# Deferred evacuation of the last projection half before the S5 readout, with a new argument on the shared `half` helper and a longer PE warm-up

A Trainium2 kernel in Tile, reviewed for correctness before it was run.

## The reference

~~~python
import math
import jax
import jax.numpy as jnp
from jax import lax
import numpy as np
D_MODEL = 1024
BATCH = 1
SEQ = 1024
DEPTH = 1
GRID_W = 64
CTX_LEN = 256
S5_WIDTH = 512
S5_GROUP_CH = 16
S5_GROUPS = S5_WIDTH // S5_GROUP_CH
S5_STATE = 64
DT_MIN = 1e-3
DT_MAX = 1e-1
CONV_WIDTH = 512
CONV_K = 3
N_EXPERT_GROUPS = 4
EXPERTS_PER_GROUP = 8
N_EXPERTS = N_EXPERT_GROUPS * EXPERTS_PER_GROUP
EXPERT_FF = 512
TOP_K_IN_GROUP = 2
EXPERT_BLOCK = 128
IN_PROJ_WIDTH = S5_WIDTH + 3 * CONV_WIDTH + 2 * D_MODEL
ALPHA = (2.0 * DEPTH) ** 0.25
BETA = (8.0 * DEPTH) ** -0.25
LN_EPS = 1e-6
POS_BASE = 10000.0
kernel_name = 'hybrid_s5_shortconv_hmoe_prefix_block'
def _layer_norm(x, gain=None, bias=None):
    xf = x.astype(jnp.float32)
    mu = xf.mean(-1, keepdims=True)
    var = jnp.square(xf - mu).mean(-1, keepdims=True)
    y = (xf - mu) * lax.rsqrt(var + LN_EPS)
    if gain is not None:
        y = y * gain.astype(jnp.float32) + bias.astype(jnp.float32)
    return y.astype(x.dtype)
def _modulate(xn, shift, scale):
    return xn * (1.0 + scale) + shift
def _sincos_2d(rows, cols, dim):
    q = dim // 4
    omega = 1.0 / (POS_BASE ** (jnp.arange(q, dtype=jnp.float32) / q))
    r = jnp.arange(rows, dtype=jnp.float32)[:, None] * omega
    cl = jnp.arange(cols, dtype=jnp.float32)[:, None] * omega
    r_emb = jnp.concatenate([jnp.sin(r), jnp.cos(r)], -1)
    c_emb = jnp.concatenate([jnp.sin(cl), jnp.cos(cl)], -1)
    emb = jnp.concatenate([jnp.broadcast_to(r_emb[:, None, :], (rows, cols, 2 * q)),
                           jnp.broadcast_to(c_emb[None, :, :], (rows, cols, 2 * q))], -1)
    return emb.reshape(rows * cols, dim)
def _ssm_combine(e1, e2):
    a1r, a1i, b1r, b1i = e1
    a2r, a2i, b2r, b2i = e2
    return (a1r * a2r - a1i * a2i, a1r * a2i + a1i * a2r,
            a2r * b1r - a2i * b1i + b2r, a2r * b1i + a2i * b1r + b2i)
def _s5_groups(u):
    b, l, _ = u.shape
    return u.reshape(b, l, S5_GROUPS, S5_GROUP_CH).astype(jnp.float32)
def _s5_dir(lp, d):
    return (lp['s5_log_dt_' + d], lp['s5_a_re_' + d], lp['s5_a_im_' + d],
            lp['s5_b_re_' + d], lp['s5_b_im_' + d])
def _s5_states(ug, log_dt, a_re, a_im, b_re, b_im, s0, reverse):
    f32 = jnp.float32
    dt = jnp.exp(log_dt.astype(f32))[:, None]
    a_re = a_re.astype(f32)
    a_im = a_im.astype(f32)
    mag = jnp.exp(dt * a_re)
    ab_re = mag * jnp.cos(dt * a_im)
    ab_im = mag * jnp.sin(dt * a_im)
    den = a_re * a_re + a_im * a_im
    x_re = ab_re - 1.0
    f_re = (x_re * a_re + ab_im * a_im) / den
    f_im = (ab_im * a_re - x_re * a_im) / den
    b_re = b_re.astype(f32)
    b_im = b_im.astype(f32)
    bb_re = f_re[..., None] * b_re - f_im[..., None] * b_im
    bb_im = f_re[..., None] * b_im + f_im[..., None] * b_re
    bu_re = jnp.einsum('blgc,gnc->blgn', ug, bb_re)
    bu_im = jnp.einsum('blgc,gnc->blgn', ug, bb_im)
    if s0 is not None:
        s0_re, s0_im = s0
        edge = -1 if reverse else 0
        bu_re = bu_re.at[:, edge].add(ab_re * s0_re - ab_im * s0_im)
        bu_im = bu_im.at[:, edge].add(ab_re * s0_im + ab_im * s0_re)
    l = ug.shape[1]
    a_seq_re = jnp.broadcast_to(ab_re, (1, l) + ab_re.shape)
    a_seq_im = jnp.broadcast_to(ab_im, (1, l) + ab_im.shape)
    _, _, s_re, s_im = lax.associative_scan(_ssm_combine, (a_seq_re, a_seq_im, bu_re, bu_im),
                                            reverse=reverse, axis=1)
    return s_re, s_im
def _edge_state(s_re, s_im, reverse):
    e = 0 if reverse else -1
    return (s_re[:, e], s_im[:, e])
def _s5_readout(s_re, s_im, c_re, c_im):
    return (jnp.einsum('blgn,gcn->blgc', s_re, c_re.astype(jnp.float32))
            - jnp.einsum('blgn,gcn->blgc', s_im, c_im.astype(jnp.float32)))
def _short_conv(v, w, row_w):
    b, l, ch = v.shape
    seg = l if row_w is None else row_w
    vr = v.reshape(b * (l // seg), seg, ch)
    vp = jnp.pad(vr, ((0, 0), (1, 1), (0, 0)))
    out = w[0] * vp[:, :-2] + w[1] * vp[:, 1:-1] + w[2] * vp[:, 2:]
    return out.reshape(b, l, ch)
def _token_mixer(h, lp, row_w, s0_f, s0_b):
    b, l, _ = h.shape
    proj = h @ lp['w_in']
    o1 = S5_WIDTH
    o2 = o1 + CONV_WIDTH
    o3 = o2 + CONV_WIDTH
    o4 = o3 + CONV_WIDTH
    o5 = o4 + D_MODEL
    u_a, z_b, gate_b, gate_c = proj[..., :o1], proj[..., o1:o2], proj[..., o2:o3], proj[..., o3:o4]
    merge_a, merge_b = proj[..., o4:o5], proj[..., o5:]
    ug = _s5_groups(u_a)
    sf_re, sf_im = _s5_states(ug, *_s5_dir(lp, 'f'), s0_f, False)
    y_a = _s5_readout(sf_re, sf_im, lp['s5_c_re_f'], lp['s5_c_im_f'])
    fin_f = _edge_state(sf_re, sf_im, False)
    sb_re, sb_im = _s5_states(ug, *_s5_dir(lp, 'b'), s0_b, True)
    y_a = y_a + _s5_readout(sb_re, sb_im, lp['s5_c_re_b'], lp['s5_c_im_b'])
    fin_b = _edge_state(sb_re, sb_im, True)
    y_a = (y_a + lp['s5_d'].astype(jnp.float32) * ug).reshape(b, l, S5_WIDTH).astype(h.dtype)
    ya = jax.nn.gelu(y_a)
    out_a = (ya @ lp['s5_w_glu_val']) * jax.nn.sigmoid(ya @ lp['s5_w_glu_gate'])
    v = _short_conv(gate_c * z_b, lp['conv_w'], row_w)
    out_b = (gate_b * v) @ lp['conv_w_out']
    merged = jax.nn.sigmoid(merge_a) * out_a + jax.nn.sigmoid(merge_b) * out_b
    return merged @ lp['w_o'], fin_f, fin_b
def _routed_experts(hf, e_idx, w_gate, w_up, w_down):
    t, k = e_idx.shape
    d = hf.shape[-1]
    n_exp = w_gate.shape[0]
    n_assign = t * k
    flat_e = e_idx.reshape(n_assign)
    order = jnp.argsort(flat_e)
    sorted_e = flat_e[order]
    counts = jnp.zeros((n_exp,), jnp.int32).at[flat_e].add(1)
    padded = (counts + EXPERT_BLOCK - 1) // EXPERT_BLOCK * EXPERT_BLOCK
    pad_end = jnp.cumsum(padded)
    pad_start = pad_end - padded
    start = jnp.cumsum(counts) - counts
    dest = pad_start[sorted_e] + jnp.arange(n_assign, dtype=jnp.int32) - start[sorted_e]
    n_blocks = (n_assign + EXPERT_BLOCK - 1) // EXPERT_BLOCK + n_exp
    n_rows = n_blocks * EXPERT_BLOCK
    src_tok = jnp.full((n_rows,), t, jnp.int32).at[dest].set(order // k)
    h_pad = jnp.concatenate([hf, jnp.zeros((1, d), hf.dtype)], 0)
    xb = h_pad[src_tok].reshape(n_blocks, EXPERT_BLOCK, d)
    block_e = jnp.minimum(jnp.searchsorted(pad_end, jnp.arange(n_blocks, dtype=jnp.int32) * EXPERT_BLOCK,
                                           side='right'), n_exp - 1)
    def _expert_block(args):
        xblk, e = args
        hid = jax.nn.silu(xblk @ w_gate[e]) * (xblk @ w_up[e])
        return hid @ w_down[e]
    yb = lax.map(_expert_block, (xb, block_e)).reshape(n_rows, d)
    dest_of_assign = jnp.zeros((n_assign,), jnp.int32).at[order].set(dest)
    return yb[dest_of_assign].reshape(t, k, d)
def _hier_moe(h, lp):
    b, l, d = h.shape
    f32 = jnp.float32
    hf = h.reshape(b * l, d)
    g_logits = (hf @ lp['router_w_group']).astype(f32) + lp['router_b_group'].astype(f32)
    g_prob = jax.nn.softmax(g_logits, axis=-1)
    g_idx = jnp.argmax(g_logits, axis=-1).astype(jnp.int32)
    p_group = jnp.take_along_axis(g_prob, g_idx[:, None], axis=-1)
    e_logits = ((hf @ lp['router_w_expert']).astype(f32) + lp['router_b_expert'].astype(f32)
                ).reshape(-1, N_EXPERT_GROUPS, EXPERTS_PER_GROUP)
    e_sel = jnp.take_along_axis(e_logits, g_idx[:, None, None], axis=1)[:, 0]
    e_prob = jax.nn.softmax(e_sel, axis=-1)
    top_p, top_i = lax.top_k(e_prob, TOP_K_IN_GROUP)
    weights = p_group * top_p / top_p.sum(-1, keepdims=True)
    e_idx = g_idx[:, None] * EXPERTS_PER_GROUP + top_i.astype(jnp.int32)
    y = _routed_experts(hf, e_idx, lp['exp_w_gate'], lp['exp_w_up'], lp['exp_w_down'])
    out = jnp.einsum('tkd,tk->td', y.astype(f32), weights)
    return out.astype(h.dtype).reshape(b, l, d)
def setup_inputs(seed: int = 0) -> dict:
    key = jax.random.key(seed)
    ks = iter(jax.random.split(key, 48))
    f32 = jnp.float32
    def nrm(shape, scale):
        return jax.random.normal(next(ks), shape, f32) * scale
    def s5_dir():
        log_dt = jax.random.uniform(next(ks), (DEPTH, S5_GROUPS), f32, math.log(DT_MIN), math.log(DT_MAX))
        a_re = -0.5 + nrm((DEPTH, S5_GROUPS, S5_STATE), 0.01)
        a_im = math.pi * jnp.arange(S5_STATE, dtype=f32) + nrm((DEPTH, S5_GROUPS, S5_STATE), 0.01)
        b_re = nrm((DEPTH, S5_GROUPS, S5_STATE, S5_GROUP_CH), (2 * S5_GROUP_CH) ** -0.5)
        b_im = nrm((DEPTH, S5_GROUPS, S5_STATE, S5_GROUP_CH), (2 * S5_GROUP_CH) ** -0.5)
        c_re = nrm((DEPTH, S5_GROUPS, S5_GROUP_CH, S5_STATE), 0.5)
        c_im = nrm((DEPTH, S5_GROUPS, S5_GROUP_CH, S5_STATE), 0.5)
        return log_dt, a_re, a_im, b_re, b_im, c_re, c_im
    x = nrm((BATCH, SEQ, D_MODEL), 1.0)
    c = nrm((BATCH, D_MODEL), 1.0)
    ctx = nrm((BATCH, CTX_LEN, D_MODEL), 1.0)
    c_ctx = nrm((D_MODEL,), 1.0)
    w_ada = nrm((DEPTH, D_MODEL, 6 * D_MODEL), 0.5 * D_MODEL ** -0.5)
    b_ada = nrm((DEPTH, 6 * D_MODEL), 0.02)
    w_in = nrm((DEPTH, D_MODEL, IN_PROJ_WIDTH), D_MODEL ** -0.5)
    f_par = s5_dir()
    b_par = s5_dir()
    s5_d = nrm((DEPTH, S5_GROUPS, S5_GROUP_CH), 1.0)
    s5_w_glu_val = nrm((DEPTH, S5_WIDTH, D_MODEL), BETA * S5_WIDTH ** -0.5)
    s5_w_glu_gate = nrm((DEPTH, S5_WIDTH, D_MODEL), S5_WIDTH ** -0.5)
    conv_w = nrm((DEPTH, CONV_K, CONV_WIDTH), CONV_K ** -0.5)
    conv_w_out = nrm((DEPTH, CONV_WIDTH, D_MODEL), BETA * CONV_WIDTH ** -0.5)
    w_o = nrm((DEPTH, D_MODEL, D_MODEL), BETA * D_MODEL ** -0.5)
    ln1_g = 1.0 + nrm((DEPTH, D_MODEL), 0.02)
    ln1_b = nrm((DEPTH, D_MODEL), 0.02)
    router_w_group = nrm((DEPTH, D_MODEL, N_EXPERT_GROUPS), D_MODEL ** -0.5)
    router_b_group = nrm((DEPTH, N_EXPERT_GROUPS), 0.01)
    router_w_expert = nrm((DEPTH, D_MODEL, N_EXPERTS), D_MODEL ** -0.5)
    router_b_expert = nrm((DEPTH, N_EXPERTS), 0.01)
    exp_w_gate = nrm((DEPTH, N_EXPERTS, D_MODEL, EXPERT_FF), D_MODEL ** -0.5)
    exp_w_up = nrm((DEPTH, N_EXPERTS, D_MODEL, EXPERT_FF), D_MODEL ** -0.5)
    exp_w_down = nrm((DEPTH, N_EXPERTS, EXPERT_FF, D_MODEL), BETA * EXPERT_FF ** -0.5)
    ln2_g = 1.0 + nrm((DEPTH, D_MODEL), 0.02)
    ln2_b = nrm((DEPTH, D_MODEL), 0.02)
    return {
        'x': x, 'c': c, 'ctx': ctx, 'c_ctx': c_ctx,
        'w_ada': w_ada, 'b_ada': b_ada, 'w_in': w_in,
        's5_log_dt_f': f_par[0], 's5_a_re_f': f_par[1], 's5_a_im_f': f_par[2],
        's5_b_re_f': f_par[3], 's5_b_im_f': f_par[4], 's5_c_re_f': f_par[5], 's5_c_im_f': f_par[6],
        's5_log_dt_b': b_par[0], 's5_a_re_b': b_par[1], 's5_a_im_b': b_par[2],
        's5_b_re_b': b_par[3], 's5_b_im_b': b_par[4], 's5_c_re_b': b_par[5], 's5_c_im_b': b_par[6],
        's5_d': s5_d, 's5_w_glu_val': s5_w_glu_val, 's5_w_glu_gate': s5_w_glu_gate,
        'conv_w': conv_w, 'conv_w_out': conv_w_out, 'w_o': w_o,
        'ln1_g': ln1_g, 'ln1_b': ln1_b,
        'router_w_group': router_w_group, 'router_b_group': router_b_group,
        'router_w_expert': router_w_expert, 'router_b_expert': router_b_expert,
        'exp_w_gate': exp_w_gate, 'exp_w_up': exp_w_up, 'exp_w_down': exp_w_down,
        'ln2_g': ln2_g, 'ln2_b': ln2_b,
    }
def reference(x, c, ctx, c_ctx, w_ada, b_ada, w_in,
              s5_log_dt_f, s5_a_re_f, s5_a_im_f, s5_b_re_f, s5_b_im_f, s5_c_re_f, s5_c_im_f,
              s5_log_dt_b, s5_a_re_b, s5_a_im_b, s5_b_re_b, s5_b_im_b, s5_c_re_b, s5_c_im_b,
              s5_d, s5_w_glu_val, s5_w_glu_gate, conv_w, conv_w_out, w_o, ln1_g, ln1_b,
              router_w_group, router_b_group, router_w_expert, router_b_expert,
              exp_w_gate, exp_w_up, exp_w_down, ln2_g, ln2_b):
    stacked = dict(
        w_ada=w_ada, b_ada=b_ada, w_in=w_in,
        s5_log_dt_f=s5_log_dt_f, s5_a_re_f=s5_a_re_f, s5_a_im_f=s5_a_im_f, s5_b_re_f=s5_b_re_f,
        s5_b_im_f=s5_b_im_f, s5_c_re_f=s5_c_re_f, s5_c_im_f=s5_c_im_f,
        s5_log_dt_b=s5_log_dt_b, s5_a_re_b=s5_a_re_b, s5_a_im_b=s5_a_im_b, s5_b_re_b=s5_b_re_b,
        s5_b_im_b=s5_b_im_b, s5_c_re_b=s5_c_re_b, s5_c_im_b=s5_c_im_b,
        s5_d=s5_d, s5_w_glu_val=s5_w_glu_val, s5_w_glu_gate=s5_w_glu_gate,
        conv_w=conv_w, conv_w_out=conv_w_out, w_o=w_o, ln1_g=ln1_g, ln1_b=ln1_b,
        router_w_group=router_w_group, router_b_group=router_b_group,
        router_w_expert=router_w_expert, router_b_expert=router_b_expert,
        exp_w_gate=exp_w_gate, exp_w_up=exp_w_up, exp_w_down=exp_w_down,
        ln2_g=ln2_g, ln2_b=ln2_b)
    rows = x.shape[1] // GRID_W
    x = x + _sincos_2d(rows, GRID_W, x.shape[-1]).astype(x.dtype)
    for layer in range(DEPTH):
        lp = {name: arr[layer] for name, arr in stacked.items()}
        mod_lat = jax.nn.silu(c) @ lp['w_ada'] + lp['b_ada']
        mod_ctx = jax.nn.silu(c_ctx) @ lp['w_ada'] + lp['b_ada']
        sh1, sc1, g1, sh2, sc2, g2 = jnp.split(mod_lat[:, None, :], 6, axis=-1)
        csh1, csc1, cg1, csh2, csc2, cg2 = jnp.split(mod_ctx, 6, axis=-1)
        h_ctx = _modulate(_layer_norm(ctx), csh1, csc1)
        if layer == DEPTH - 1:
            ug_ctx = _s5_groups(h_ctx @ lp['w_in'][:, :S5_WIDTH])
            s0_f = _edge_state(*_s5_states(ug_ctx, *_s5_dir(lp, 'f'), None, False), False)
            s0_b = _edge_state(*_s5_states(ug_ctx, *_s5_dir(lp, 'b'), None, True), True)
        else:
            mix_ctx, s0_f, s0_b = _token_mixer(h_ctx, lp, None, None, None)
            ctx = _layer_norm(ALPHA * ctx + cg1 * mix_ctx, lp['ln1_g'], lp['ln1_b'])
            h2_ctx = _modulate(_layer_norm(ctx), csh2, csc2)
            ctx = _layer_norm(ALPHA * ctx + cg2 * _hier_moe(h2_ctx, lp), lp['ln2_g'], lp['ln2_b'])
        h = _modulate(_layer_norm(x), sh1, sc1)
        mix, _, _ = _token_mixer(h, lp, GRID_W, s0_f, s0_b)
        x = _layer_norm(ALPHA * x + g1 * mix, lp['ln1_g'], lp['ln1_b'])
        h2 = _modulate(_layer_norm(x), sh2, sc2)
        x = _layer_norm(ALPHA * x + g2 * _hier_moe(h2, lp), lp['ln2_g'], lp['ln2_b'])
    return x
_drawn_inputs = setup_inputs
def setup_inputs(seed=0):
    import zlib
    import numpy as np
    out = dict(_drawn_inputs(seed))
    spreads = {}
    factors = {'ctx': 64.0,
     'c_ctx': 64.0,
     'b_ada': 5.313,
     's5_log_dt_f': 60.472,
     's5_a_re_f': 64.0,
     's5_a_im_f': 48.952,
     's5_b_re_f': 64.0,
     's5_b_im_f': 60.136,
     's5_c_re_f': 64.0,
     's5_c_im_f': 63.68,
     's5_log_dt_b': 62.208,
     's5_a_re_b': 64.0,
     's5_a_im_b': 44.816,
     's5_b_re_b': 64.0,
     's5_b_im_b': 57.2,
     's5_c_re_b': 62.944,
     's5_c_im_b': 61.168,
     's5_d': 3.354,
     's5_w_glu_gate': 6.749,
     'ln1_g': 9.187,
     'router_b_group': 64.0,
     'router_b_expert': 64.0,
     'ln2_g': 7.215,
     'ln2_b': 7.311,
     'ln1_b': 7.981,
     'router_w_group': 3.687,
     'router_w_expert': 3.584,
     'exp_w_gate': 3.408,
     'exp_w_up': 3.186,
     'exp_w_down': 3.208}
    for name, (base, spread) in spreads.items():
        noise = np.random.default_rng([zlib.crc32(name.encode()), seed]).standard_normal(out[name].shape)
        drawn = base * np.exp(spread * noise) if base else spread * noise
        out[name] = jnp.asarray(drawn.astype(out[name].dtype))
    for name, factor in factors.items():
        out[name] = (out[name] * factor).astype(out[name].dtype)
    return out
~~~

## The kernel before

This version passed the check below.

Parts that the change does not touch are left out, as marked.

~~~python
import math
from itertools import count
from contextlib import ExitStack
import concourse.bass as bass
import concourse.tile as tile
from concourse import mybir
from concourse.masks import make_identity
from concourse._compat import with_exitstack
F32 = mybir.dt.float32
F32R = mybir.dt.float32r
BF16 = mybir.dt.bfloat16
I32 = mybir.dt.int32
AF = mybir.ActivationFunctionType
ALU = mybir.AluOpType
AX = mybir.AxisListType
PSUM = bass.MemoryType.PSUM
DRAM = bass.MemoryType.DRAM
P = 128
T = 1024
D = 1024
NT = T // P
NK = D // P
NE = 32
FF = 512
NPAIR = 16
CH = 8
NJ = T // CH
NJC = 32
ALPHA = 2.0 ** 0.25
EPS = 1e-6
SLOTS = 128
NB = 8
BIG = 128.0
HUGE = 1e30
MAGIC = 12582912.0
# ... lines 36 to 43 left out
def block_kernel(ctx: ExitStack, tc: tile.TileContext, I, out):
    nc = tc.nc
    V, S, G, PE = nc.vector, nc.scalar, nc.gpsimd, nc.tensor
    def pool(stack, name, bufs=1, **kw):
        return stack.enter_context(tc.tile_pool(name=name, bufs=bufs, reuse_waits="tile", **kw))
# ... lines 49 to 51 left out
    def dram(name, shape, dtype=F32):
        return scratch.tile(shape, dtype, tag=name, name=name)
    def sb(pl, name, shape, dtype=F32, **kw):
        return pl.tile(shape, dtype, tag=kw.pop("tag", name), name=name, **kw)
# ... lines 56 to 79 left out
    def mm3(ps, a, b, first, last):
        PE.matmul(ps, a[0], b[0], start=first, stop=False)
        PE.matmul(ps, a[0], b[1], start=False, stop=False)
        PE.matmul(ps, a[1], b[0], start=False, stop=last)
    def warm(ps, us):
        for _ in range(round(us / 0.425)):
            PE.matmul(ps[:, 0:256], ident, ident.unsqueeze(1).to_broadcast([P, 2, P]), start=True, stop=True)
# ... lines 87 to 116 left out
    MARK = object()
# ... lines 118 to 254 left out
    GN, DN = 6, 4
    RW, XT, XN, MR = {}, {}, {}, {}
    SEQ = [0, 1, 2, ("c", 0), ("c", 1), 3, 4, 5, 6, 7]
    def load_x(x):
        if x < len(SEQ):
            k = SEQ[x]
            XT[x] = sb(lp, "xt", [P, D], bufs=4)
            ld(XT[x], I["x"][k] if type(k) is int else I["ctx"][k[1]])
    def load_g(g):
        RW["g", g] = sb(rawp, "raw", [P, 2, NK, P], bufs=GN)
# ... lines 265 to 272 left out
    ROW = {}
    def ada_pe(g):
        w = RW.pop(("g", g))
        pr = sb(ps1, "pu", [P, 512], bufs=2)
        for k in range(NK):
# ... lines 278 to 285 left out
    def ada_dve(d):
        w = RW.pop(("d", d))
        acc = sb(rawp, "acc", [P, 2, P], bufs=DN)
        for k in range(NK):
            for v in range(2):
# ... lines 291 to 294 left out
                yield
        ACC.append(acc)
    def ada_sum(d):
        for v in range(2):
            PE.matmul(mt_ps[:, 2 * GN + d, v:v + 1], ACC[d][:, v], ones, start=True, stop=True)
    ACC = []
    PP = {}
    def pos_pe(x):
        if x < len(SEQ) and type(SEQ[x]) is int:
            PP[x] = sb(ps1, "pp", [P, 512], bufs=2)
            PE.matmul(PP[x], sel[:, SEQ[x], :], cemb, start=True, stop=True)
    def pos_pool(x):
        if x < len(SEQ) and type(SEQ[x]) is int:
            G.tensor_tensor(XT[x][:, 0:512], XT[x][:, 0:512], posr, op=ALU.add)
    def ln_a(x):
# ... lines 310 to 312 left out
        if x in PP:
            V.tensor_add(xt[:, 512:1024], xt[:, 512:1024], PP.pop(x))
            ld(xs_d[SEQ[x]], xt)
        MR[x] = ln_stats(lp, xt)
    def ln_n(x):
        if x < len(SEQ):
            XN[x] = sb(lp, "xn", [P, D], bufs=3)
            V.tensor_scalar(XN[x], XT.pop(x), *MR.pop(x), op0=ALU.subtract, op1=ALU.mult)
    TM = {}
    TP = {}
    def ln_p(x):
        if x < len(SEQ):
            xn = XN.pop(x)
            for q in range(2):
                TP[x, q] = sb(ps1, "tp", [P, 4, P], bufs=3)
                if q == 0 and x in (0, 2, 5):
                    warm(TP[x, q].rearrange("p a b -> p (a b)"), (0.85, 0, 2.1, 0, 0, 1.3)[x])
                for z in range(4):
                    PE.transpose(TP[x, q][:, z, :], xn[:, (4 * q + z) * P:(4 * q + z + 1) * P], ident)
    def ln_m(x):
        if x < len(SEQ):
            which = 0 if type(SEQ[x]) is int else 1
            for q in range(2):
                pt = TP.pop((x, q))
                TM[x, q] = sb(lp, "tm", [P, 4, P], bufs=3)
                for z in range(4):
# ... lines 339 to 344 left out
    def ln_h(x, q, eng):
        if x >= len(SEQ):
            return
        k = SEQ[x]
        off = k * P if type(k) is int else CO + k[1] * P
        tm = TM.pop((x, q))
        a, b = hh[:, 4 * q:4 * q + 4, off:off + P], hl[:, 4 * q:4 * q + 4, off:off + P]
        V.tensor_copy(a, tm)
# ... lines 353 to 355 left out
    def split_u(i, eng):
        split(wuh[:, 2 * i:2 * i + 2], wul[:, 2 * i:2 * i + 2], RW.pop(("u", i)), eng)
    def gemm_x(i, mid=None):
        pu = sb(ps1, "pu", [P, 512], bufs=2)
        if mid:
            warm(pu, 1.3)
        for k in range(NK):
            if mid and k == 4:
# ... lines 364 to 366 left out
    UT, UC = {}, {}
# ... lines 368 to 388 left out
    UNITS = [("m", 0), ("m", 1), ("m", 2)]
# ... lines 390 to 392 left out
    COL = {"z": 0, "b": 4, "c": 8, "m": 12}
    UW, WS = {}, {}
# ... lines 395 to 398 left out
    def split_unit(i, eng=G):
        if i < len(UNITS):
            WS[i] = sb(wq, "wh", [P, NK, P], F32R), sb(wq, "wl", [P, NK, P], F32R)
            split(*WS[i], UW.pop(i), eng)
    CO = T - 2 * P
    small = prep_small(lp, sa, sbm)
# ... lines 405 to 410 left out
    def weave2(*gens):
        live = list(gens)
        while live:
            for g in list(live):
                if next(g, live) is live:
                    live.remove(g)
    load_g(0)
# ... lines 418 to 437 left out
    def take(g, n):
        for _ in range(n):
            if next(g, MARK) is MARK:
                return
            yield
# ... lines 443 to 486 left out
    gemm_x(0, lambda: ln_t(1))
    ln_a(2)
    ln_h(1, 0, V)
    ln_h(1, 1, V)
    ln_n(2)
    for x, k in enumerate(SEQ):
        load_x(x + 5)
        if x:
            ln_t(x + 1)
            if type(k) is int:
                gemm_x(k)
        pos_pool(x + 4)
        ln_a(x + 3)
        if x:
            ln_h(x + 1, 0, V)
            ln_n(x + 2)
            ln_h(x + 1, 1, G)
        for _ in take(small, (12, 0, 1, 1, 1, 1, 1, 2, 40, 0)[x]):
            pass
        for f, m in plan.get(k, ()):
            f(m)
        pos_pe(x + 4)
        if k == 6:
            se.close()
            gp = ExitStack()
            rawq = pool(gp, "rawq", 4, side="right")
            wq = pool(gp, "wq", 2, side="right")
            for i in range(2):
                load_unit(i)
            split_unit(0, V)
    st1.close()
    sgp = pool(gp, "sgp", 3, side="right")
    acp = pool(gp, "acp", 1, side="right")
    tps = ExitStack()
    pst = pool(tps, "pst", 4, space=PSUM)
    gps = ExitStack()
    psg = pool(gps, "psg", 2, space=PSUM)
    def half_mm(i, n):
        pg = sb(psg, f"g{n}", [P, 512])
        wh, wl = WS[i]
        for k in range(NK):
            mm3(pg, (wh[:, k, :], wl[:, k, :]), (hh[:, k, n * 512:(n + 1) * 512], hl[:, k, n * 512:(n + 1) * 512]),
                k == 0, k == NK - 1)
        if n:
            del WS[i]
        return pg
    CV = {}
    def post(i, n, pg):
        kind, m = UNITS[i]
        c = slice(n * 512, (n + 1) * 512)
        if kind == "m":
            sg = sb(sgp, "sg", [P, 512])
            S.activation(sg, pg, AF.Sigmoid)
            later(sig_d[m, :, c], sg)
        elif kind == "z":
            if n == 0:
                CV[m] = [sb(*((cvp, "z"), (cvp, "z"), (s5c, "uch"), (s5c, "ucl"))[m], [P, T])]
            S.activation(CV[m][0][:, c], pg, AF.Copy)
        elif kind == "c":
            v = CV[m][0]
            V.tensor_mul(v[:, c], pg, v[:, c])
            if n:
                ac = sb(acp, "ac", [P, T])
                CV[m].append(ac)
                w0, w1, w2 = (cw[:, q, m:m + 1] for q in range(3))
                S.activation(ac, v, AF.Copy, scale=w1)
                L = T - P
                def edge(t_, t0):
                    return t_[:, t0 * P:(t0 + 1) * P].rearrange("p (r j) -> p r j", j=8)
                a0, a7, v0, v7 = edge(ac, 0), edge(ac, 7), edge(v, 0), edge(v, 7)
                for o, a, b in ((ac[:, P:T], v[:, 0:L], w0), (ac[:, 0:L], v[:, P:T], w2),
                                (a0[:, :, 1:8], v7[:, :, 0:7], w0), (a7[:, :, 0:7], v0[:, :, 1:8], w2)):
                    V.scalar_tensor_tensor(o, a, b, o, op0=ALU.mult, op1=ALU.add)
        else:
            vb = sb(sgp, "sg", [P, 512])
            V.tensor_mul(vb, pg, CV[m][1][:, c])
            later(vb_d[m, :, c], vb)
    hstep = [0]
    DF = []
    def later(dst, src):
        DF.append((dst, src))
    def flush():
        for dst, src in DF:
            ld(dst, src)
        DF.clear()
    def half(before=(), after=()):
        i, n = divmod(hstep[0], 2)
        hstep[0] += 1
        if n == 0:
            load_unit(i + 2)
        flush()
        if n == 0:
            split_unit(i + 1, V if hstep[0] < HP else G)
        for f in before:
            next(f, None)
        pg = half_mm(i, n)
        post(i, n, pg)
        for f in after:
            next(f, None)
    pp = ExitStack()
    sk = pool(pp, "prepk")
    sp = pool(pp, "prep")
    scm = sb(sp, "scm", [P, 4, NPAIR, 16])
    ld(scm, I["s5_c"])
    dm = sb(sp, "dm", [32, NPAIR])
    ld(dm, I["s5_d"])
    eye = sb(sp, "eye", [32, 16])
    ld(eye, I["eye"])
    ncim = sb(sp, "ncim", [P, 2, NPAIR, 16])
    QN = 4
    full = [P, QN, CH, 16]
    bpd = [sb(sp, f"bp{d}", [P, 2, QN, 32]) for d in range(2)]
    for b in bpd:
        G.memset(b, 0.0)
    cvp = pool(pp, "cvp")
    def cmul(eng, n, q, tab, d, lo, a, b, c_, d_, op_re, op_im):
        sl = slice(QN * q, QN * q + QN)
        def pw(r):
            return tab[:, d, r, sl, lo:lo + CH].unsqueeze(3).to_broadcast(full)
        def mt(ap):
            return ap[:, sl].unsqueeze(2).to_broadcast(full)
        re, im = (sb(sp, f"c{n}{z}", full, bufs=2 - n) for z in "ri")
        x, y = (sb(sp, f"c{z}", full) for z in "xy")
        eng.tensor_tensor(re, pw(0), mt(a), op=ALU.mult)
        eng.tensor_tensor(x, pw(1), mt(b), op=ALU.mult)
        eng.tensor_tensor(im, pw(0), mt(c_), op=ALU.mult)
        eng.tensor_tensor(y, pw(1), mt(d_), op=ALU.mult)
        eng.tensor_tensor(re, re, x, op=op_re)
        eng.tensor_tensor(im, im, y, op=op_im)
        return re, im
    def prep_v(q, d):
        tab, lo = (pd, 1) if d == 0 else (pa, 0)
        br, bi = bb[:, 0, d], bb[:, 1, d]
        vv = cmul(V, 0, q, tab, d, lo, br, bi, bi, br, ALU.subtract, ALU.add)
        yield
        svh, svl = sb(sp, "svh", [P, 8, 2, 64], F32R), sb(sp, "svl", [P, 8, 2, 64], F32R)
        for r in range(2):
            pt = sb(pst, "t", [P, 4, P])
            for z in range(4):
                PE.transpose(pt[:, z, :], vv[r][:, z].rearrange("p a b -> p (a b)"), ident)
            split(svh[:, :, r], svl[:, :, r], pt.rearrange("p z (g n) -> p (z g) n", g=2))
        for n, s_ in enumerate((svh, svl)):
            later(w_d[q][n, :, :, d * P:(d + 1) * P].rearrange("g s n -> s g n"),
                  s_.bitcast(F32).rearrange("p g r n -> p g (r n)"))
    def prep_r(q):
        kk = sb(sk, "kk", [32, QN, 17, 16])
        sl = slice(QN * q, QN * q + QN)
        for d in range(2):
            for h in range(2):
                V.tensor_copy(bpd[d][64 * h:64 * h + 64, :, :, 16 * h:16 * h + 16], bb[64 * h:64 * h + 64, :, d, sl])
        dd = sb(sp, "dd", [32, QN, 16])
        V.tensor_tensor(dd, dm[:, sl].unsqueeze(2).to_broadcast([32, QN, 16]),
                        eye.unsqueeze(1).to_broadcast([32, QN, 16]), op=ALU.mult)
        rr = []
        for d in range(2):
            tab, lo = (pa, 1) if d == 0 else (pd, 0)
            cr, ci, ni = scm[:, d], scm[:, 2 + d], ncim[:, d]
            if d:
                yield
            rr.append(cmul(V, d, q, tab, d, lo, cr, ci, ni, cr, ALU.subtract, ALU.subtract))
        yield
        for d in range(2):
            if d == 0:
                k0 = sb(pst, "t", [P, 512])[0:32, 0:QN * 16].rearrange("p (a b) -> p a b", a=QN)
                for z in range(QN):
                    for n, (d_, r) in enumerate(((0, 0), (0, 1), (1, 0), (1, 1))):
                        PE.matmul(k0[:, z, :], bpd[d_][:, r, z, :], (scm[:, d_] if r == 0 else ncim[:, d_])[:, QN * q + z, :],
                                  start=(n == 0), stop=(n == 3))
                V.tensor_add(kk[:, :, 8, :], dd, k0)
            pk = sb(pst, "t", [P, 4, P])
            for z in range(4):
                for r in range(2):
                    PE.matmul(pk[0:32, z, :], bpd[d][:, r, z, :],
                              rr[d][r][:, z].rearrange("p a b -> p (a b)"), start=(r == 0), stop=(r == 1))
            dst = kk[:, :, 9:17, :] if d == 0 else kk[:, :, 0:8, :]
            S.activation(dst, pk[0:32].rearrange("p a (t c) -> p a t c", t=CH), AF.Copy)
            rh, rl = (sb(sk, f"r{x}{d}", [P, QN, 2, P], F32R) for x in "hl")
            for r in range(2):
                split(rh[:, :, r], rl[:, :, r], rr[d][r].rearrange("p q a b -> p q (a b)"))
            for n, s_ in enumerate((rh, rl)):
                later(r_d[n, sl, :, 2 * d:2 * d + 2, :].rearrange("q p r t -> p q (r t)"),
                      s_.bitcast(F32).rearrange("p q r t -> p q (r t)"))
            yield
        kh, kl = (sb(sk, f"k{x}", [32, QN, 272], F32R) for x in "hl")
# ... lines 671 to 678 left out
    AR = {}
    def ada_to(raw, pl):
        AR["raw"], AR["pl"] = raw, pl
    BR = {}
    def ada_rest(q):
# ... lines 684 to 696 left out
        if q % 2 == 0:
            BR[q // 2].append(sb(AR["pl"], "mr", [1, 2 * P]))
        br, mr = BR[q // 2]
        pb = sb(pst, "t", [P, 512])
# ... lines 701 to 710 left out
    AQ = []
    def ada_start():
        g_ = next(aq, None)
        if g_ is not None:
            AQ.append(g_)
            next(g_)
    def ada_slot(more, lag=0):
        while len(AC) > lag:
            next(AC.pop(0), None)
        if AQ:
            AC.append(AQ.pop(0))
            next(AC[-1])
        if more:
            ada_start()
    AC = []
    ada_to((rawq, "raw"), acp)
    HP = 20
    before, after = [[] for _ in range(HP + 8)], [[] for _ in range(HP + 8)]
    for q in range(4):
        v0, v1, r = prep_v(q, 0), prep_v(q, 1), prep_r(q)
        b = 4 * q
        before[b].append(v0)
        before[b + 1].append(v1)
        after[b + 1].append(v0)
        before[b + 2].append(r)
        before[b + 3].append(r)
        after[b + 2].append(v1)
        after[b + 3].append(r)
        after[b + 4].append(r)
        before[b + 6 if q < 3 else b + 5].append(r)
        if q < 3:
            after[b + 8].append(prep_m(q))
    V.tensor_scalar(ncim, scm[:, 2:4], -1.0, None, op0=ALU.mult)
    for h in range(HP):
        half(before[h], after[h])
        if h > 2 and h % 2 == 0:
            ada_slot(True)
# ... lines 748 to 755 left out
    WT, UP, VJ = {}, {}, {}
# ... lines 757 to 762 left out
        for h in range(2):
            g = 2 * pr + h
            PE.transpose(pt[:, h * P:(h + 1) * P], uj[:, g].rearrange("p s c -> p (s c)"), ident)
        uh, ul = sb(s5w, "uh", [P, 2, P], F32R), sb(s5w, "ul", [P, 2, P], F32R)
        split(uh, ul, pt[:, 0:256].rearrange("p (a b) -> p a b", a=2))
        UP[pr] = uh, ul
    def in_b(pr):
        w = WT.pop(pr)
        wh, wl = w[:, 0], w[:, 1]
        uh, ul = UP.pop(pr)
        vj = sb(s5w, "vj", [P, 4, 2, 64])
        vjc = sb(s5w, "vjc", [NJC, 4, 2, 64])
        pvs = []
        for h in range(2):
            pv = sb(pst, "t", [P, 512])
            mm3(pv[:, 0:384], (uh[:, h, :], ul[:, h, :]), (wh[:, h, :], wl[:, h, :]), True, True)
            pvs.append(pv)
        pc = sb(pst, "t", [P, 512])
        for h in range(2):
            g = 2 * pr + h
            mm3(pc[0:NJC, h * 256:(h + 1) * 256], (uch[:, g, :], ucl[:, g, :]), (wh[:, h, 0:256], wl[:, h, 0:256]), True, True)
        for h in range(2):
            S.activation(vj[:, :, h, :], pvs[h][:, 0:256].rearrange("p (a b) -> p a b", a=4), AF.Copy)
            V.tensor_copy(uj[:, 2 * pr + h].rearrange("p s c -> p (s c)"), pvs[h][:, 256:384])
        V.tensor_copy(vjc, pc[0:NJC].rearrange("p (h a b) -> p a h b", h=2, a=4))
        VJ[pr] = vj, vjc
    def in_c(pr, pt):
        vj, vjc = VJ.pop(pr)
        pv = sb(pst, "t", [P, 4, P])
        pc = pt[:, 256:256 + 4 * NJC].rearrange("p (a b) -> p a b", a=4)
        for dr in range(4):
            PE.transpose(pv[:, dr, :], vj[:, dr].rearrange("p a b -> p (a b)"), ident)
        for dr in range(4):
            PE.transpose(pc[:, dr, :], vjc[:, dr].rearrange("p a b -> p (a b)"), ident[0:NJC, 0:NJC])
        for d in range(2):
            for src, dst, n in ((pv, vs, NJ), (pc, vc, NJC)):
                s_ = src[:, 2 * d:2 * d + 2, :]
                o_ = dst[:, 1:n + 1, :].rearrange("p j (d r q) -> p d r q j", d=2, r=2)[:, d, :, pr, :]
                if n == NJ:
                    S.activation(o_, s_ if d == 0 else s_[:, :, ::-1], AF.Copy)
                else:
                    V.tensor_copy(o_, s_ if d == 0 else s_[:, :, ::-1])
    def scan_step(buf, i):
        cur, new = (buf[:, i + x, :].rearrange("p (d r q) -> p d r q", d=2, r=2) for x in range(2))
        t = [sb(s5w, f"sa{d}", [P, 2, 2, NPAIR], bufs=2) for d in range(2)]
        for d in range(2):
            V.tensor_tensor(t[d], cur[:, d].unsqueeze(2).to_broadcast([P, 2, 2, NPAIR]), kc[:, d], op=ALU.mult)
        for r in range(2):
            for d in range(2):
                V.tensor_tensor(new[:, d], new[:, d], t[d][:, r], op=ALU.add)
    for pr in range(2):
        in_w(pr)
    flush()
    for j in range(-2, NPAIR):
        if j == 0:
            next(prep_m(3))
        in_w(j + 4)
        flush()
        pt = sb(pst, "t", [P, 512])
        if j + 2 < NPAIR:
            in_a(j + 2, pt)
        if j in (-1, 2, 6, 9, 12):
            half()
        if 0 <= j + 1 < NPAIR:
            in_b(j + 1)
        if j >= 0:
            in_c(j, pt)
        if j >= 0 and j % 2 == 0:
            ada_slot(True)
    def scans():
        for i in range(NJC):
            scan_step(vc, i)
            yield
        V.tensor_copy(vs[:, 0, :], vc[:, NJC, :])
        yield
        for i in range(NJ):
            scan_step(vs, i)
            yield
    sc_ = scans()
    def steps(n):
        for _ in range(n):
            next(sc_, None)
        yield
    while hstep[0] < 49:
        half([steps(7)])
    half([steps(200)])
    pw_.close()
    ysp = pool(mid, "ysp")
    ys = sb(ysp, "ys", [P, 4, CH, P])
    ro = ExitStack()
    rp = pool(ro, "ro", 2)
    rpad = [sb(rp, f"rp{i}", [P, 2, 4, 256], F32R, bufs=1) for i in range(2)]
    for a in rpad:
        G.memset(a.bitcast(F32), 0.0)
    RS = {}
    def ro_w(pr):
        if pr < NPAIR:
            for h in range(2):
                s_ = slice(64 * h, 64 * h + 64)
                for n in range(2):
                    ld(rpad[pr % 2][s_, n, :, h * P:(h + 1) * P].bitcast(F32), r_d[n, pr, s_])
    def ro_a(pr):
        if pr < NPAIR:
            sh_, sl_ = RS[pr] = sb(rp, "ssh", [P, 4, P], F32R), sb(rp, "ssl", [P, 4, P], F32R)
            for d in range(2):
                src = vs[:, 0:NJ, :].rearrange("p j (d r q) -> p d r q j", d=2, r=2)[:, d, :, pr, :]
                if d == 1:
                    src = src[:, :, ::-1]
                split(sh_[:, 2 * d:2 * d + 2], sl_[:, 2 * d:2 * d + 2], src, V if d and pr > 12 else G)
        yield
    def ro_b(pr):
        r = rpad[pr % 2]
        sh_, sl_ = RS.pop(pr)
        py = sb(pst, "t", [P, 512])[:, 0:256]
        warm(py, {0: 1.7, 9: 1.3, 12: 1.3, 13: 4.0, 15: 0.85}.get(pr, 0))
        for dr in range(4):
            mm3(py, (sh_[:, dr, :], sl_[:, dr, :]), (r[:, 0, dr, :], r[:, 1, dr, :]), dr == 0, dr == 3)
        yv = uj[:, 2 * pr:2 * pr + 2].rearrange("p g s c -> p (g s c)")
        V.tensor_add(yv, yv, py)
        if pr != 11:
            ro_w(pr + 2)
        if pr % 4 == 3:
            m = pr // 4
            S.activation(ys[:, m].rearrange("p t (g c) -> p t g c", c=16),
                         uj[:, 8 * m:8 * m + 8].rearrange("p g t c -> p t g c"), AF.Gelu_apprx_tanh)
        yield
    ro_w(0)
    ro_w(1)
    for pr in range(2):
        next(ro_a(pr))
    for j in range(12):
        flush()
        if j:
            next(ro_a(j + 1))
        if j % 2 == 0:
            half()
        next(ro_b(j))
        if j % 2 == 0:
            ada_slot(j < 8)
    flush()
    gp.close()
    ph1.close()
    gps.close()
    gts = ExitStack()
    gt = pool(gts, "gt", 2, side="right")
    ph4 = ExitStack()
    ga = pool(ph4, "ga", 3, side="right")
    yp = pool(ph4, "ya", side="right")
    yh, yl = sb(yp, "yh", [P, 4, T], F32R), sb(yp, "yl", [P, 4, T], F32R)
    gw = pool(ph4, "gw", 2, side="right")
    vp = pool(ph4, "va", side="right")
    vh, vl = sb(vp, "vh", [P, 4, T], F32R), sb(vp, "vl", [P, 4, T], F32R)
    gw2 = pool(ph4, "gw2", 2, side="right")
    pgs = ExitStack()
    psA = pool(pgs, "psA", 2, space=PSUM)
    def ya_t(m):
        for q in range(2):
            pt = sb(pst, "t", [P, 4, P])
            for z in range(4):
                PE.transpose(pt[:, z, :], ys[:, m, 4 * q + z, :], ident)
            split(yh[:, m, q * 512:(q + 1) * 512], yl[:, m, q * 512:(q + 1) * 512], pt.rearrange("p a b -> p (a b)"))
    WN = ("w_cout", "w_gate", "w_val")
    GR, WG, SG, PS = {}, {}, {}, {}
    def glu_load(m, xs=(1, 2, 0)):
        for x in xs if m < NK else ():
            GR[m, x] = sb(ga, "gr", [P, 4, P])
            ld(GR[m, x], I[WN[x]][m])
    def glu_split(m, xs=(1, 2, 0), eng=V):
        for x in xs if m < NK else ():
            WG[m, x] = sb(gw if x else gw2, f"wh{x}", [P, 4, P], F32R), sb(gw if x else gw2, f"wl{x}", [P, 4, P], F32R)
            split(*WG[m, x], GR.pop((m, x)), eng)
    def vb_load(i):
        GR["v", i] = sb(ga, "gr", [P, 512])
        ld(GR["v", i], vb_d[i // 2, :, (i % 2) * 512:(i % 2 + 1) * 512])
    def vb_split(i, eng):
        m, c = i // 2, slice((i % 2) * 512, (i % 2 + 1) * 512)
        split(vh[:, m, c], vl[:, m, c], GR.pop(("v", i)), eng)
    def sig_load(m, n):
        if m < NK:
            SG[m, n] = sb(gt, "sga", [P, 512]), sb(gt, "sgb", [P, 512])
            for t_, r in zip(SG[m, n], (m, 8 + m)):
                ld(t_, sig_d[r, :, n * 512:(n + 1) * 512])
    def glu_mm(m, n, x, ks=range(4)):
        if ks[0] == 0:
            PS[m, n, x] = sb(psA, ("po", "pg")[x], [P, 512]) if x < 2 else sb(pst, "t", [P, 512])
        a, b = WG[m, x]
        rh, rl = (yh, yl) if x else (vh, vl)
        c = slice(n * 512, (n + 1) * 512)
        for k in ks:
            mm3(PS[m, n, x], (a[:, k, :], b[:, k, :]), (rh[:, k, c], rl[:, k, c]), k == 0, k == 3)
    def glu_post(m, n):
        sga, sgb = SG.pop((m, n))
        po, pg, pv = (PS.pop((m, n, x)) for x in range(3))
        sgm = sb(gt, "sgm", [P, 512])
        S.activation(sgm, pg, AF.Sigmoid)
        V.tensor_mul(sgm, sgm, sga)
        V.tensor_mul(sgb, po, sgb)
        V.tensor_mul(sga, pv, sgm)
        V.tensor_add(sga, sga, sgb)
        for z in range(4):
            split(MG[4 * n + z][:, 0, m, :], MG[4 * n + z][:, 1, m, :], sga[:, z * P:(z + 1) * P])
    VO = [0, 2, 4, 6, 1, 3, 5, 7]
    vl_ = iter(VO)
    def vb_step(i, eng):
        vb_split(VO[i], eng)
        x = next(vl_, None)
        if x is not None:
            vb_load(x)
    glu_load(0, (0,))
    vb_load(next(vl_))
    vb_load(next(vl_))
    ro_w(13)
    next(ro_a(13))
    glu_split(0, (0,), V)
    vb_load(next(vl_))
    vb_step(0, V)
# ... lines 979 to 1022 left out
    MG = [sb(bigp, "raw", [P, 2, NK, P], F32R) for _ in range(NT)]
# ... lines 1024 to 1027 left out
    for m in range(NK):
# ... lines 1029 to 1033 left out
        for n in range(2):
# ... lines 1035 to 1044 left out
            if m == 4 and n == 0:
                OW = [sb(hia, "hi", [P, D]) for _ in range(3)]
# ... lines 1047 to 1060 left out
    for i in range(3, NK):
        OW.append(sb(lop, "lo", [P, D]) if i < 7 else sb(o2, "tt", [P, D]))
        ld(OW[i], I["w_o"][i])
        if i == 6:
            flush()
    WO = [None] * NK
# ... lines 1067 to 1080 left out
    NX = 3
# ... lines 1082 to 1119 left out
    def pick(pl, i):
        rr = sb(pl, "rr", [P, 2, 6, NE], BF16, bufs=3) if pl is q1 else pl
        return rr, V.tensor_tensor(rr, k2[:, i].unsqueeze(2).to_broadcast([P, 2, 6, NE]),
                                   vals[:, i].unsqueeze(3).to_broadcast([P, 2, 6, NE]), op=ALU.mult)
    WB = []
    def place(pl, i, b0, rr, ps):
        oa = sb(pl, "oa", [P, 2, 2 * P], BF16, bufs=3) if pl is q1 else pl
        if b0:
            yield V.scalar_tensor_tensor(oa, iota.unsqueeze(1).to_broadcast([P, 2, 2 * P]), float(SLOTS * b0),
# ... lines 1129 to 1132 left out
        if not b0:
            warm(WB[0], 0.85)
        place_pe(i, oa, rr, ps)
    def place_pe(i, oa, rr, ps):
# ... lines 1137 to 1140 left out
    def decode(pl, ps, out, ints):
        us = []
        for b in range(2):
            v = ps[b].rearrange("p (f e) -> p f e", f=6)
            u = pl[b] if pl else sb(gt, "sgm", [P, 6, NE])
            us.append(u)
            V.tensor_copy(u[:, 0:2], v[:, 0:2])
            V.scalar_tensor_tensor(u[:, 0], u[:, 1], float(P), u[:, 0], op0=ALU.mult, op1=ALU.add)
            for dst in (out, ints)[::-1] if ints is not None else (out,):
                V.tensor_scalar(dst[:, b, :, 0], u[:, 0], -1.0, None, op0=ALU.add)
            yield
        for b, u in enumerate(us):
            V.tensor_copy(u[:, 2:6], ps[b].rearrange("p (f e) -> p f e", f=6)[:, 2:6])
            V.scalar_tensor_tensor(u[:, 2], u[:, 2], float(T), u[:, 0], op0=ALU.mult, op1=ALU.add)
            for dst in (out, ints) if ints is not None else (out,):
                V.tensor_scalar(dst[:, b, :, 1], u[:, 2], -1.0, None, op0=ALU.add)
            V.tensor_tensor(u[:, 3], u[:, 3], u[:, 4], op=ALU.add)
# ... lines 1158 to 1161 left out
    STOP = object()
    def route(i0, n):
        def t(name, *w):
            return sb(q1, name, [P, 4] + list(w))[:, 0:n]
        def bro(ap, w):
            return ap.to_broadcast([P, n, w])
        def first_max(src, w, mx, oh, after=()):
            io = i128[:, 0:w].unsqueeze(1).to_broadcast([P, n, w])
            tmp, idx = t(f"tmp{w}", w), t(f"idx{w}", 1)
            yield V.tensor_reduce(mx, src, axis=AX.X, op=ALU.max)
            yield V.tensor_tensor(tmp, src, bro(mx, w), op=ALU.is_equal)
            yield from after
            yield V.scalar_tensor_tensor(tmp, tmp, -BIG, io8[:, 0:w].unsqueeze(1).to_broadcast([P, n, w]), op0=ALU.mult, op1=ALU.add)
            yield V.tensor_reduce(idx, tmp, axis=AX.X, op=ALU.min)
# ... lines 1176 to 1226 left out
    def affine(dst, src, mu, rs, gain, bias, eng):
        V.scalar_tensor_tensor(dst, src, mu, gain, op0=ALU.subtract, op1=ALU.mult)
        if eng is V:
            V.scalar_tensor_tensor(dst, dst, rs, bias, op0=ALU.mult, op1=ALU.add)
        else:
            S.activation(dst, dst, AF.Copy, scale=rs)
            G.tensor_tensor(dst, dst, bias, op=ALU.add)
    def gemm_o(i, mid=()):
        mid = dict(mid)
        pm = [sb(psb, f"pm{n}", [P, 512]) for n in range(2)]
        for k, n in [(k, n) for k in range(NK) for n in range(2)] if i < NT - 1 else [(k, n) for n in range(2) for k in range(NK)]:
# ... lines 1238 to 1240 left out
            if i == k == n == 0:
                warm(pm[0], 1.3)
                PE.matmul(pm[0], a[0], b[0], start=True, stop=False)
                warm(pm[1], 1.7)
                PE.matmul(pm[0], a[0], b[1], start=False, stop=False)
                PE.matmul(pm[0], a[1], b[0], start=False, stop=False)
# ... lines 1247 to 1249 left out
    def stats(src, out, st=None, fill=()):
        if st is None:
            st = sb(o2, "st", [P, 2, 6], bufs=4)
            for n in range(2):
# ... lines 1254 to 1273 left out
    def stage_a(i, fill=()):
        pm = PM.pop(i)
        xa = XA_.pop(i)
        tt = sb(o2, "tt", [P, D])
        for n in range(2):
# ... lines 1279 to 1288 left out
    def stage_b(i, fill=()):
        x1 = X1.pop(i)
        o = []
        yield from stats(x1, o, fill=fill)
# ... lines 1293 to 1299 left out
    def stage_ab(i, fill):
        pm = PM.pop(i)
        xa = XA_.pop(i)
        tt = sb(o2, "tt", [P, D])
        st = sb(o2, "st", [P, 2, 6], bufs=4)
# ... lines 1305 to 1323 left out
    HT = {}
    def stage_c1(i):
        ht = HT[i] = sb(o2, "ht", [P, NK, P], bufs=1)
        h2 = H2.pop(i)
        for q in range(2):
            pt = sb(ps5, "tp", [P, 4, P], bufs=2)
# ... lines 1330 to 1332 left out
    def stage_c2(i):
        ht = HT.pop(i)
        pl = PL[i] = misc[:, 36 * (i % 3):36 * (i % 3) + 36]
        for k in range(NK):
# ... lines 1337 to 1340 left out
    def weave(main, side, lead=0):
# ... lines 1342 to 1344 left out
        while live:
            for g in list(live):
                if next(g, live) is live:
                    live.remove(g)
    POOL_LO = ()
    RAW = {}
# ... lines 1351 to 1355 left out
    XL = []
    def dma_w():
        x = next(ahead, None)
        if x is not None:
            RAW[x] = sb(bigp, "raw", [P, 2 * D])
            ld(RAW[x], I["w_exp"][seq[x[0]], x[1]])
        elif len(XL) < 5:
# ... lines 1363 to 1365 left out
            else:
                ld(t_[:, 0], I["ln2_g"].partition_broadcast(P))
                ld(t_[:, 1], I["ln2_b"].partition_broadcast(P))
            XL.append(t_)
    GR = []
    SP = {}
    gi = count(NK)
    def first_hi(x):
        i, n = divmod(x, 2)
        GR.append(granule(x))
        S.activation(GR[x][0], RAW[0, i][:, n * D:(n + 1) * D], AF.Copy)
    def first_lo(x, eng):
# ... lines 1378 to 1385 left out
    PM = {}
    none = iter(())
    PL = {}
    def until_stop(g):
        for x in g:
            if x is STOP:
                return
            yield x
# ... lines 1394 to 1405 left out
    for s in range(NT):
# ... lines 1407 to 1420 left out
        if s >= 1:
            m.append(stage_a(s - 1, fill))
        if s >= 2:
            m.append(logits(s - 2, PL[s - 2]))
        if s >= 1:
            m.append(stage_b(s - 1, fill))
        weave(chain(*m), until_stop(r0) if s == 5 else none, 8)
    dma_w()
    WB.append(sb(psb, "pm0", [P, 512]))
    warm(WB[0], 1.3)
    stage_c1(6)
    stage_c2(6)
    warm(WB[0], 5.5)
    stage_ab(7, fill)
    G.memset(xgs[0], 0.0)
# ... lines 1436 to 1438 left out
    stage_c2(7)
    warm(WB[0], 0.85)
    weave2(fill, tables(0, 4))
    run(until_stop(r1))
    run(logits(7, PL[7]))
    warm(WB[0], 1.7)
    weave2(until_stop(r2), chain(r1, w1, tables(4, 3), w2))
    run(until_stop(r2))
    warm(WB[0], 0.85)
    for x in range(5, 8):
        first_hi(x)
# ... lines 1450 to 1506 left out
    def hsplit(hf, a="hh", b="hl"):
# ... lines 1508 to 1512 left out
        return a, b
    def down(e, hs, py):
        for k in range(4):
            w = piece(e, 4 + k // 2, k % 2, D)
            for n in range(2):
                c = slice(n * 512, (n + 1) * 512)
                mm3(py[n], (hs[0][:, k, :], hs[1][:, k, :]), (w[0][:, c], w[1][:, c]), k == 0, k == 3)
    def weigh(py, e, b):
        yt = sb(wk, "yt", [P, D])
        for n in range(2):
            c = slice(n * 512, (n + 1) * 512)
            V.scalar_tensor_tensor(yt[:, c], py[n], tbf[:, b, seq[e], 2:3], g2[:, c], op0=ALU.mult, op1=ALU.mult)
        return yt
    def emit(py, e, b):
        scatter(weigh(py, e, b), e, b)
    def scatter(yt, e, b):
        G.indirect_dma_start(out=y_d, out_offset=bass.IndirectOffsetOnAxis(ap=tbi[:, b, seq[e], 1:2], axis=0),
                             in_=yt, in_offset=None, bounds_check=2 * T - 1, oob_is_err=False)
    XO = [[sb(wk, f"xo{x}{q}", [P, 4, P], F32R) for x in "hl"] for q in range(2)]
# ... lines 1532 to 1567 left out
    NBV = {}
# ... lines 1569 to 1574 left out
    def load_nb(e):
        return nc.values_load(nbi[0:1, seq[e]:seq[e] + 1] if type(e) is int else e[0:1, :], min_val=0, max_val=NB)
    GU = [[sb(psm, f"{x}{i}", [P, FF]) for x in "gu"] for i in range(2)]
    ybank = [sb(psm, f"y{n}", [P, 512]) for n in range(2)]
    warm(ybank[0], 4.7)
    XA = xhalf(xgs[0], 0)
    take_lo((2, 3), V)
    XB = xhalf(xgs[0], 1)
# ... lines 1583 to 1604 left out
    YT = []
# ... lines 1606 to 1628 left out
    def y_raw():
        y = sb(bigp, "raw", [P, 2, D])
        YT.append((y[:, 0], y[:, 1]))
    for e in range(NE):
        nxt = e + 1 < NE
        A, B = GU[e % 2], GU[(e + 1) % 2]
        part(e, 1, 0, XB, A[0])
        if nxt:
            XA = xhalf(xgs[(e + 1) % NX], 0)
# ... lines 1638 to 1659 left out
        if nxt:
            spl(e, 5)
            XB = xhalf(xgs[(e + 1) % NX], 1)
# ... lines 1663 to 1708 left out
    YC = 640
# ... lines 1710 to 1798 left out
def _build(nc, arrays):
    I = {n: nc.dram_tensor(f"in_{n}", a.shape, mybir.dt.from_np(a.dtype), kind="ExternalInput").ap()
         for n, a in arrays.items()}
    out = nc.dram_tensor("out_0", (NT, P, D), F32, kind="ExternalOutput").ap()
# ... lines 1803 to 1815 left out
~~~

## The change

The change takes the PSUM evacuation of the last projection half before the readout out of the tail of the state scan, so that the first readout splits are issued ahead of it. `half` gains a `held` list: when one is given, the finished PSUM tile is parked there with its unit index, and the caller runs `post` later. The half that calls `steps(200)` uses it, and `post(*held.pop())` follows the first two `ro_a` calls. The warm-up ahead of the first readout matmul grows from 1.7 to 4.7 µs, to keep the PE clock up across the longer wait.

~~~diff
--- before.py
+++ after.py
@@ -568,9 +568,9 @@
     def flush():
         for dst, src in DF:
             ld(dst, src)
         DF.clear()
-    def half(before=(), after=()):
+    def half(before=(), held=None):
         i, n = divmod(hstep[0], 2)
         hstep[0] += 1
         if n == 0:
             load_unit(i + 2)
@@ -579,11 +579,12 @@
             split_unit(i + 1, V if hstep[0] < HP else G)
         for f in before:
             next(f, None)
         pg = half_mm(i, n)
-        post(i, n, pg)
-        for f in after:
-            next(f, None)
+        if held is None:
+            post(i, n, pg)
+        else:
+            held.append((i, n, pg))
     pp = ExitStack()
     sk = pool(pp, "prepk")
     sp = pool(pp, "prep")
     scm = sb(sp, "scm", [P, 4, NPAIR, 16])
@@ -844,9 +845,10 @@
             next(sc_, None)
         yield
     while hstep[0] < 49:
         half([steps(7)])
-    half([steps(200)])
+    held = []
+    half([steps(200)], held)
     pw_.close()
     ysp = pool(mid, "ysp")
     ys = sb(ysp, "ys", [P, 4, CH, P])
     ro = ExitStack()
@@ -873,9 +875,9 @@
     def ro_b(pr):
         r = rpad[pr % 2]
         sh_, sl_ = RS.pop(pr)
         py = sb(pst, "t", [P, 512])[:, 0:256]
-        warm(py, {0: 1.7, 9: 1.3, 12: 1.3, 13: 4.0, 15: 0.85}.get(pr, 0))
+        warm(py, {0: 4.7, 9: 1.3, 12: 1.3, 13: 4.0, 15: 0.85}.get(pr, 0))
         for dr in range(4):
             mm3(py, (sh_[:, dr, :], sl_[:, dr, :]), (r[:, 0, dr, :], r[:, 1, dr, :]), dr == 0, dr == 3)
         yv = uj[:, 2 * pr:2 * pr + 2].rearrange("p g s c -> p (g s c)")
         V.tensor_add(yv, yv, py)
@@ -889,8 +891,9 @@
     ro_w(0)
     ro_w(1)
     for pr in range(2):
         next(ro_a(pr))
+    post(*held.pop())
     for j in range(12):
         flush()
         if j:
             next(ro_a(j + 1))
~~~

## The check

The check is the build for the chip, then a run in the instruction-level simulator with its race detector on. The run must end, and the outputs must be finite and agree with the reference within bounds. The ways it can end:

A. it passes
B. a data race: two accesses to the same memory (SBUF, PSUM or DRAM) that nothing orders, a PSUM bank conflict among them
C. a semaphore race: a wait that different increments can meet, or an increment or clear that is not ordered with a wait and can change what the wait sees
D. deadlock or hang: instructions wait on each other for ever, whether the build finds the cycle, the simulator stops, or the run times out
E. NaN or inf turns up in an output or on the way
F. wrong values: finite, but they differ from the reference by more than the check allows
G. a read of memory that was never written or still holds another tile's data, or an access out of bounds
H. the build refuses the kernel: no space, an operand or instruction that the hardware rules do not allow, or a check of the builder such as low-precision accumulation
I. the chip stops the program with an error

## The review, before the run

**Least trusted place: the other callers of `half`.** The second positional parameter was `after`, a list of generators to advance. It is now `held`, a list to append to, tested with `if held is None`.

The calls in the in-projection loop (`half()`), the scan loop (`half([steps(7)])`) and the readout loop (`half()`) pass no second argument and are safe. The prep loop is not in the diff, and the hunk offsets (+1, then +2) leave no room for an edit there. It still reads:

`for h in range(HP): half(before[h], after[h])`

`after[h]` is a list, possibly empty, and never None. So in each of the 20 trips `held.append((i, n, pg))` runs. `post` is skipped, and no generator in `after` is advanced.

**What is lost, for q = 0 (b = 0).**
- `v0` is advanced by `before[0]` only, and `v1` by `before[1]` only. Each stops at the first `yield` of `prep_v`. The transposes, the split into `svh/svl` and `later(w_d[q]...)` sat behind `after[1]` and `after[2]`, so they never run.
- `r` gets `before[2]`, `before[3]` and `before[6]`: three of five advances. The third runs the d = 0 readout part. The d = 1 part, with its `r_d` stores, and the `kh/kl` tail never run.
- `prep_m(0..2)` sat in `after[8]`, `after[12]` and `after[16]` and never starts. Only `next(prep_m(3))` remains.
- The posts of the first ten units are dropped. Their `sig_d` rows, any `CV[m]` entries and any `vb_d` rows are never produced.

**First consumer.** After the prep loop, `in_w(0)` and `in_w(1)` fill `WT`, whose columns `in_b` uses as `wh[:, h, 0:256]` and, in the 384-wide product, the remaining 128. The shown producer of the first 256 is `prep_v`'s `later(w_d[q]...)`. The remaining 128 appear to come from `prep_m`, whose body is not shown. For q = 0 neither runs, so the scratch tile `w_d[0]` has no writer when it is read. It is possible that the build may already reject this. If it builds, the load brings NaN into the matmuls of `in_b`. Later readers are broken too: `ro_w` reads the d = 1 rows of `r_d`, `sig_load` reads missing `sig_d` rows, and `vb_load` may read missing `vb_d` rows.

A Python `KeyError` on `CV[m]` is possible if a `c` or `b` unit falls after half 20 while its `z` fell before it. The hidden part of `UNITS` decides that.

**Slots in the prep loop.** Tag `c0r` has two slots. `r` of q = 0 now reads its d = 0 tile at half 6, after the q = 1 tiles of halves 4 and 5 were written. The half-4 tile has no reader left and frees its slot. A slot deadlock is unlikely. The `psg` tiles are simply overwritten unread, which is harmless.

**The intended part is sound.**
- hstep 49 gives i = 24, n = 1. Its `pg` has tag `g1` with two buffers. It is posted before the readout loop's next `half()`, so the slot cannot cycle.
- `sgp` and `acp` live on `gp`, which closes after the readout loop. `pw_.close()` does not touch them.
- Any `later` store from that post is flushed at j = 0, before `gp.close()`.
- `held` is a fresh list holding one item, so `pop` returns the right tuple.
- The warm-up issues round(4.7/0.425) = 11 matmuls of 256 columns into `py`, each with `start=True`. The real group begins with `start` at dr == 0, so the junk is overwritten.

No new unordered access or semaphore appears, because Tile tracks every one. Numerics would be unchanged if the data existed.

Chances: A 1, B 1, C 1, D 6, E 22, F 2, G 46, H 20, I 1.

Forecast: G

## The result

The version produced NaN or inf.

~~~text
NonfiniteError: w_d0_65 has 98304 nan elements, 100%
~~~

## The repair

A later version passed the same check. Against the failing version:

~~~diff
--- before.py
+++ after.py
@@ -563,33 +563,35 @@
             later(vb_d[m, :, c], vb)
     hstep = [0]
     DF = []
     def later(dst, src):
         DF.append((dst, src))
     def flush():
         for dst, src in DF:
             ld(dst, src)
         DF.clear()
-    def half(before=(), held=None):
+    def half(before=(), after=(), held=None):
         i, n = divmod(hstep[0], 2)
         hstep[0] += 1
         if n == 0:
             load_unit(i + 2)
         flush()
         if n == 0:
             split_unit(i + 1, V if hstep[0] < HP else G)
         for f in before:
             next(f, None)
         pg = half_mm(i, n)
         if held is None:
             post(i, n, pg)
         else:
             held.append((i, n, pg))
+        for f in after:
+            next(f, None)
     pp = ExitStack()
     sk = pool(pp, "prepk")
     sp = pool(pp, "prep")
     scm = sb(sp, "scm", [P, 4, NPAIR, 16])
     ld(scm, I["s5_c"])
     dm = sb(sp, "dm", [32, NPAIR])
     ld(dm, I["s5_d"])
     eye = sb(sp, "eye", [32, 16])
     ld(eye, I["eye"])
@@ -841,19 +843,19 @@
             yield
     sc_ = scans()
     def steps(n):
         for _ in range(n):
             next(sc_, None)
         yield
     while hstep[0] < 49:
         half([steps(7)])
     held = []
-    half([steps(200)], held)
+    half([steps(200)], held=held)
     pw_.close()
     ysp = pool(mid, "ysp")
     ys = sb(ysp, "ys", [P, 4, CH, P])
     ro = ExitStack()
     rp = pool(ro, "ro", 2)
     rpad = [sb(rp, f"rp{i}", [P, 2, 4, 256], F32R, bufs=1) for i in range(2)]
     for a in rpad:
         G.memset(a.bitcast(F32), 0.0)
     RS = {}
~~~

## Which parts matter

Each of these was run through the same check:

- only the part of the repair at lines 572 to 572 (from `def half(before=(), held=None):`) of the failing version: was refused by the build ("IndexError: pop from empty list /   line 1814, in kernel: _build(nc, arrays) /   line 1807, in _build: block_kernel(tc, I, out)")
- only the part of the repair at lines 850 to 850 (from `half([steps(200)], held)`) of the failing version: produced NaN or inf, as before
- the repair without its part at lines 587 to 587 (from `pp = ExitStack()`) of the failing version: produced NaN or inf, as before
- the repair without its part at lines 850 to 850 (from `half([steps(200)], held)`) of the failing version: was refused by the build ("IndexError: pop from empty list /   line 1816, in kernel: _build(nc, arrays) /   line 1809, in _build: block_kernel(tc, I, out)")

## Why

**The fault.** The change replaced the second positional parameter of `half`: `def half(before=(), after=()):` became `def half(before=(), held=None):`. It also deleted the loop `for f in after:` / `next(f, None)`. The prep loop was not edited and still calls `half(before[h], after[h])`. Its list of generators now binds to `held`.

`after[h]` is a list, sometimes empty, and never None. In all 20 trips (`HP = 20`) the branch `held.append((i, n, pg))` is taken. Two things are lost: `post` is not called, and no generator in `after[h]` is advanced.

**How the message comes about, for q = 0.**
- `before[0]` advances `v0` and `before[1]` advances `v1`, each to the first `yield` of `prep_v`.
- The second advances sat in `after[1]` and `after[2]`. Behind them lie the transposes, the split into `svh` and `svl`, and `later(w_d[q][n, :, :, d * P:(d + 1) * P]...`. They never run.
- `prep_m(0)` sat only in `after[8]` and never starts.
- After the loop, `in_w(0)` and `in_w(1)` are called. Their load is left out above, but `in_b` takes its weights from `WT`. Nothing has written `w_d[0]`, and the simulator fills unwritten memory with NaN.

The tool reports `w_d0_65 has 98304 nan elements, 100%`. `in_b` uses 384 columns per `h`, on 128 rows, with two values of `h` per pair: 2 × 128 × 384 = 98304. That fits one high or low plane of one pair's weights, with nothing in it written. That reading, and taking the name for `w_d[0]`, are inferences, since the declaration and the load are left out.

**What the repair does.**
- The loop restored before `pp = ExitStack()` (line 587) advances the `after` generators again. The repair without it still gave NaN. In that run `held` was None throughout the prep loop, so the posts ran there. The missing advances alone are therefore enough for the failure.
- The signature at line 572 makes `after` the second parameter again, so the prep loop binds as it did before and its posts run. Alone it was refused with `IndexError: pop from empty list`: the call `half([steps(200)], held)` now bound the list to `after`, `post` ran at once, and `held.pop()` found nothing.
- The keyword at line 850, `held=held`, is needed because of that new order. The repair without it gave the same `IndexError`. Alone it changed nothing, because the prep loop still bound wrongly.

The two `IndexError` runs stopped in `_build`, so they say nothing about the NaN. The three parts together restore the lost work, so this is a cure and does not merely silence the check. The later `post(*held.pop())` and the 4.7 µs warm-up are unchanged in the passing version and have nothing to do with the fault.

**Not settled.** The skipped posts alone were not run. `later(sig_d[m, :, c], sg)` would be missing for the "m" units among the first ten, so `sig_load` would read unwritten rows, but the NaN in `w_d` came first. Missing `r_d` stores from `prep_r` were not isolated either. The repair without line 572 was not run.

## On a chip

Yes, it would do harm: the stores to `w_d[0]` are never issued, so the input matmuls would multiply by whatever bytes the scratch DRAM held, and other scratch data would be missing too. This rests on the code; what a chip would find in that memory is not shown.

## The review in hindsight

The review named the cause and the first tensor to fail: `half(before[h], after[h])` binding to `held`, `prep_v` stopped at its first `yield`, and `w_d[0]` "has no writer when it is read". Counting the advances of each generator decided that.

It chose G, at 46 against 22 for E. What went wrong is the choice of letter, for which the review gives no reason of its own. The possibility in "Tile gives a tile its slot at first write, so the build may already reject this" did not come about, and it does not argue for G over E. The next sentence, "If it builds, the load brings NaN into the matmuls of `in_b`", was right about the NaN, though the tool named `w_d0_65` and not those matmuls, and it points to E.

The build did not reject it, and the tool named the scratch tile itself. Nothing shown puts an earlier tile's bytes under it. What the tool reported of it is the simulator's NaN fill, and that is E.

The `KeyError` on `CV[m]` that it allowed for did not occur either. Its account of the intended deferral as sound agrees with the passing version, which keeps it.

## What to carry to other kernels

When a parameter of a shared helper is removed or replaced, list every call site and bind its positional arguments to the new signature, above all those outside the diff. A test such as `is None` lets a list of the wrong meaning through without an error. Where generators carry deferred work, count the advances each one still receives and find which stores lie behind the missing ones. Pass a rarely used option by keyword: here the passing version needed `held=held`, and without it the list bound to the wrong parameter again.
